# A change to a kernel

A Trainium2 kernel in raw Bass. Each change is traced through the code before it is run; then its result is given, and at the end why.

## The inputs

From the reference program:

~~~python
D_MODEL = 1024
BATCH = 1
SEQ = 512
DEPTH = 2
CHUNK = 64
N_MIXERS = 2
N_LAYERS_A = (DEPTH + 1) // 2
N_LAYERS_B = DEPTH // 2
EPS = 1e-6
DN_HEADS = 8
DN_DK = 128
DN_DV = 128
DN_CONV = 4
DN_QK = DN_HEADS * DN_DK
DN_V = DN_HEADS * DN_DV
DN_CONV_DIM = 2 * DN_QK + DN_V
DN_IN = DN_CONV_DIM + DN_V + 2 * DN_HEADS
SW_HEADS = 16
SW_KV_HEADS = 4
SW_HEAD_DIM = 64
SW_GROUPS = SW_HEADS // SW_KV_HEADS
SW_WINDOW = 128
SW_WINDOW_CHUNKS = SW_WINDOW // CHUNK
SW_IN = (SW_HEADS + 2 * SW_KV_HEADS) * SW_HEAD_DIM
ROPE_THETA = 10000.0
D_FF = 4 * D_MODEL
PLE_DIM = 256
kernel_name = "hybrid_deltanet_swa_sink_encoder"
_drawn_inputs = setup_inputs
def setup_inputs(seed: int = 0) -> dict:
    key = jax.random.key(seed)
    ks = jax.random.split(key, 24)
    f32 = jnp.float32
    nrm = lambda k, shape, scale: jax.random.normal(k, shape, f32) * scale
    return {
        "x": nrm(ks[0], (BATCH, SEQ, D_MODEL), 1.0),
        "p": nrm(ks[1], (DEPTH, BATCH, SEQ, PLE_DIM), 1.0),
        "positions": jax.random.randint(ks[2], (BATCH, 1), 0, 4096, jnp.int32)
                     + jnp.arange(SEQ, dtype=jnp.int32)[None, :],
        "norm_mix": 1.0 + nrm(ks[3], (DEPTH, D_MODEL), 0.02),
        "norm_mlp": 1.0 + nrm(ks[4], (DEPTH, D_MODEL), 0.02),
        "norm_ple": 1.0 + nrm(ks[5], (DEPTH, D_MODEL), 0.02),
        "norm_final": 1.0 + nrm(ks[6], (D_MODEL,), 0.02),
        "dn_w_in": nrm(ks[7], (N_LAYERS_A, D_MODEL, DN_IN), D_MODEL ** -0.5),
        "dn_conv_w": nrm(ks[8], (N_LAYERS_A, DN_CONV, DN_CONV_DIM), DN_CONV ** -0.5),
        "dn_a_log": jnp.log(jax.random.uniform(ks[9], (N_LAYERS_A, DN_HEADS), f32, 1.0, 16.0)),
        "dn_dt_bias": 1.0 + nrm(ks[10], (N_LAYERS_A, DN_HEADS), 0.1),
        "dn_norm_w": 1.0 + nrm(ks[11], (N_LAYERS_A, DN_DV), 0.02),
        "dn_w_out": nrm(ks[12], (N_LAYERS_A, DN_V, D_MODEL), DN_V ** -0.5),
        "sw_w_in": nrm(ks[13], (N_LAYERS_B, D_MODEL, SW_IN), D_MODEL ** -0.5),
        "sw_b_in": nrm(ks[14], (N_LAYERS_B, SW_IN), 0.02),
        "sw_sinks": nrm(ks[15], (N_LAYERS_B, SW_HEADS), 0.5),
        "sw_w_out": nrm(ks[16], (N_LAYERS_B, SW_HEADS * SW_HEAD_DIM, D_MODEL), (SW_HEADS * SW_HEAD_DIM) ** -0.5),
        "sw_b_out": nrm(ks[17], (N_LAYERS_B, D_MODEL), 0.02),
        "mlp_w_up": nrm(ks[18], (DEPTH, D_MODEL, D_FF), D_MODEL ** -0.5),
        "mlp_w_down": nrm(ks[19], (DEPTH, D_FF, D_MODEL), D_FF ** -0.5),
        "ple_w_proj": nrm(ks[20], (DEPTH, PLE_DIM, D_MODEL), PLE_DIM ** -0.5),
        "ple_w_gate": nrm(ks[21], (DEPTH, D_MODEL, D_MODEL), D_MODEL ** -0.5),
    }
def setup_inputs(seed=0):
    import zlib
    import numpy as np
    out = dict(_drawn_inputs(seed))
    spreads = {}
    factors = {'norm_mix': 3.163,
     'norm_mlp': 2.704,
     'norm_ple': 64.0,
     'norm_final': 7.349,
     'dn_dt_bias': 43.844,
     'dn_norm_w': 5.718,
     'sw_b_in': 13.629,
     'sw_sinks': 64.0,
     'sw_b_out': 39.712,
     'dn_a_log': 5.94}
    for name, (base, spread) in spreads.items():
        noise = np.random.default_rng([zlib.crc32(name.encode()), seed]).standard_normal(out[name].shape)
        drawn = base * np.exp(spread * noise) if base else spread * noise
        out[name] = __import__('jax').numpy.asarray(drawn.astype(out[name].dtype))
    for name, factor in factors.items():
        out[name] = (out[name] * factor).astype(out[name].dtype)
    return out
~~~

## The kernel

This version passes the check below. Parts that the changes do not touch are left out, as marked.

~~~python
import math
from contextlib import ExitStack
import numpy as np
import concourse.bass as bass
from concourse import mybir
F32 = mybir.dt.float32
F32R = mybir.dt.float32r
I32 = mybir.dt.int32
ALU = mybir.AluOpType
ACT = mybir.ActivationFunctionType
AX = mybir.AxisListType.X
P = 128
D = 1024
S = 512
KT = D // P
NT = S // P
CH = 64
EPS = 1e-6
HEADS_A = 8
CONV = 4
GATE_COLS = 2 * HEADS_A
EARLY = HEADS_A - 2
HD = 64
KVH = 4
GRP = 4
HALF = HD // 2
# ... lines 27 to 32 left out
SCALE = HD ** -0.5
TWO_PI = (6.28125, 0.0019350051879882812, 3.019916050561733e-07)
def hybrid_trunk(nc, x, p, positions, norm_mix, norm_mlp, norm_ple, norm_final,
# ... lines 36 to 39 left out
    with ctx:
        def sb(name, shape, dt=F32):
            return ctx.enter_context(nc.sbuf_tensor(name, shape, dt))
        def sem(name):
            return ctx.enter_context(nc.semaphore(name))
# ... lines 45 to 49 left out
        psum = ctx.enter_context(nc.psum_tensor("psum", [P, 8, S], F32))
        bank = [psum[:, i, :] for i in range(8)]
        ropeC, ropeS = sb("ropeC", [P, S]), sb("ropeS", [P, S])
        ident = sb("ident", [P, P])
# ... lines 54 to 60 left out
        def rng(i):
            return slice(i * P, (i + 1) * P)
# ... lines 63 to 72 left out
        def load_square(sp, n, view):
            s = n % 2
            dst = wRaw[:, s, :].rearrange("p (k n) -> p k n", k=KT)
# ... lines 76 to 115 left out
        def product(o, wh, wl, xh, xl, first, last):
            nc.tensor.matmul(o, wh, xh, start=first, stop=False)
            nc.tensor.matmul(o, wl, xh, start=False, stop=False)
            return nc.tensor.matmul(o, wh, xl, start=False, stop=last)
# ... lines 120 to 124 left out
        sinks = sb("sinks", [P, KVH, GRP])
# ... lines 126 to 128 left out
        def sbd(name, shape, dt=F32):
            return dn_mem.enter_context(nc.sbuf_tensor(name, shape, dt))
# ... lines 131 to 161 left out
        def consts_sp(sp):
# ... lines 163 to 176 left out
            for j in range(GRP):
                for f in range(2):
                    src = sw_b_in[0, 0:D].rearrange("(g j f i) -> j f g i", g=KVH, j=GRP, f=2)[j:j + 1, f]
                    sp.dma_start(rowsB[R_BQ + 2 * j + f:R_BQ + 2 * j + f + 1, :].rearrange("o (g i) -> o g i", g=KVH), src).then_inc(late_in, 16)
            for f in range(2):
                src = sw_b_in[0, D:D + KVH * HD].rearrange("(o g f i) -> o f g i", o=1, g=KVH, f=2)[:, f]
# ... lines 183 to 238 left out
        def consts_pool(pool):
            g = nc.gpsimd
            def keep(view, base, pattern, cm):
                g.affine_select(out=view, in_=view, compare_op=ALU.is_ge, fill=0.0, base=base,
                                pattern=pattern, channel_multiplier=cm)
                pool.drain()
# ... lines 245 to 291 left out
        def first_tr_pe(pe):
# ... lines 293 to 302 left out
            nc.tensor.transpose(bank[4][:, 0:P], rowsA[:], ident[:]).then_inc(cols_done, 1)
# ... lines 304 to 313 left out
        def first_tr_act(act):
            act.wait_ge(cols_done, 1)
            nc.scalar.copy(colsA[:], bank[4][:, 0:R_NORMW + 1]).then_inc(cols_ok, 1)
            act.drain()
            for k in range(KT):
                act.wait_ge(x_tr, KT + k + 1)
                nc.scalar.activation(aH[:, k, :], bank[XB[k % 4]], ACT.Copy, scale=gains[:, 0, k:k + 1]).then_inc(x_hi, 1)
# ... lines 321 to 324 left out
        def first_tr_dve(dve):
            dve.wait_ge(cols_ok, 1)
            for k in range(KT):
                dve.wait_ge(x_hi, k + 1)
                nc.vector.scalar_tensor_tensor(out=aL[:, k, :], in0=bank[XB[k % 4]], scalar=gains[:, 0, k:k + 1],
                                               in1=aH[:, k, :].bitcast(F32), op0=ALU.mult, op1=ALU.subtract).then_inc(x_lo, 1)
# ... lines 331 to 344 left out
        def gates_act(act):
            act.wait_ge(const_in, N_CONST)
            nc.scalar.copy(gwH[:], gw[:]).then_inc(gw_hi, 1)
        def gates_act2(act):
            act.wait_ge(gateT_done, 1)
            nc.scalar.copy(kHatT[0:GATE_COLS, :], bank[4][0:GATE_COLS, :]).then_inc(gateT_ok, 1)
            prep_hi(act, 1, 1)
            act.wait_ge(cols_done, 2)
            nc.scalar.copy(colsB[:], bank[7][:, 0:R_BK + 2]).then_inc(cols_ok, 1)
# ... lines 354 to 360 left out
            nc.scalar.activation(gt[:, 3], gt[:, 3], ACT.Tanh, scale=0.5).then_inc(gate_e, 1)
        def gates_act3(act):
            act.wait_ge(gate_cum, 1)
            nc.scalar.activation(gate[:, :, EG_:EL_ + 1, :].rearrange("p h q t -> p q h t"), cums, ACT.Exp).then_inc(gate_e, 1)
        def gates_dve(dve):
            v = nc.vector
            dve.wait_ge(gw_hi, 1)
            v.tensor_tensor(gwL[:], gw[:], gwH[:].bitcast(F32), ALU.subtract).then_inc(gw_lo, 1)
        def gates_dve2(dve):
# ... lines 370 to 372 left out
            v.tensor_tensor(gt[:, 0], logits[:, :, HEADS_A:].rearrange("p t h -> p h t"),
                            dtB[:].unsqueeze(2).to_broadcast([P, HEADS_A, NT]), ALU.add).then_inc(gate_v, 1)
# ... lines 375 to 405 left out
        def gates_pe2(pe):
            pe.wait_ge(rope_ok, 1)
            pe.wait_ge(late_in, N_LATE)
            nc.tensor.transpose(bank[7][:, 0:P], rowsB[:], ident[:]).then_inc(cols_done, 1)
# ... lines 410 to 446 left out
        NL = len(LEVELS)
# ... lines 448 to 498 left out
        def load_dn(sp, h, j):
            for i in range(2):
                dst = wRaw[:, j, i * D:(i + 1) * D].rearrange("p (k n) -> p k n", k=KT)
                sp.dma_start(dst, dn_in_v[:, :, bass.ds(h * P + (2 * j + i) * D, P)]).then_inc(panel_in[j], PANEL_INC // 2)
# ... lines 503 to 507 left out
        def dn_out_sp(sp):
            for m in range(4):
                n = N_DNOUT + m
                sp.wait_ge(panel_lo, n - 1)
                dst = wRaw[:, n % 2, 0:EARLY * 256].rearrange("p (k n) -> p k n", k=EARLY)
                v = dn_w_out[0][0:EARLY * P, 256 * m:256 * m + 256].rearrange("(k p) n -> p k n", p=P)
                for q in range(2):
                    ks = slice(q * EARLY // 2, (q + 1) * EARLY // 2)
                    sp.dma_start(dst[:, ks, :], v[:, ks, :]).then_inc(panel_in[n % 2], PANEL_INC // 2)
# ... lines 517 to 562 left out
        def taps_act(act, h, b, first=False):
# ... lines 564 to 566 left out
            for c in range(CONV):
                last = nc.scalar.activation(taps[:, c, c:S], bank[b % 2][:, 0:S - c], ACT.Copy,
                                            scale=convW[:, CONV - 1 - c, bass.ds(b * HEADS_A + h, 1)])
# ... lines 570 to 577 left out
        def tanh_act(act, h, b):
# ... lines 579 to 581 left out
            nc.scalar.activation(tanhT, taps[:, 0, :], ACT.Tanh, scale=0.5).then_inc(tanh_ok, 1)
# ... lines 583 to 595 left out
        def z_act(act, h):
            act.wait_ge(tile_done, 4 * h + 4)
            act.wait_ge(feat_ok, 4 * h + 2)
            nc.scalar.activation(tanhT, bank[1], ACT.Tanh, scale=0.5).then_inc(tanh_ok, 1)
# ... lines 600 to 612 left out
        def dn_step_pe(pe, b, a, p, s, out0=None):
# ... lines 614 to 622 left out
            a_ = 1 - s
            def walk(n):
# ... lines 625 to 630 left out
                nc.tensor.matmul(bank[BW][:, P:2 * P], qF[s][:, rng(n)], state[:], start=True, stop=True).then_inc(ws_done, 1)
# ... lines 632 to 660 left out
            def decay():
                pe.wait_ge(gA_ok, a + 1)
                per_tile(lambda t: nc.tensor.matmul(bank[BY][:, rng(t)], gA[:, t, :], maskIncl[:], start=True, stop=True)).then_inc(dec_done, 1)
# ... lines 664 to 670 left out
            def keys_tr():
                pe.wait_ge(dec_ok, a + 1)
                per_tile(lambda t: nc.tensor.transpose(bank[BY][:, rng(t)], kF[a_][:, rng(t)], ident[:])).then_inc(ktr_done, 1)
            def base_tr():
                pe.wait_ge(x1_ok, a + 1)
                per_tile(lambda t: nc.tensor.transpose(bank[BZ][:, rng(t)], invT[:, t, :], ident[:])).then_inc(xtr_done, 1)
# ... lines 677 to 692 left out
            def inv_tr(i):
# ... lines 694 to 696 left out
                per_tile(lambda t: nc.tensor.transpose(bank[BZ][:, rng(t)], inv[:, t, :], ident[:])).then_inc(xtr_done, 1)
            def values_tr():
                pe.wait_ge(feat_ok, 4 * a + 4)
                per_tile(lambda t: nc.tensor.transpose(bank[BZ][:, rng(t)], vF[:, rng(t)], ident[:])).then_inc(vtr_done, 1)
            def out_tr():
# ... lines 702 to 704 left out
                per_tile(lambda t: nc.tensor.transpose(bank[BS][:, rng(t)], oTok[:, t, :], ident[:])).then_inc(otr_done, 1)
# ... lines 706 to 759 left out
        def dn_step_act(act, b, a, p, s, n):
            c_ = nc.scalar
            def q_part(n):
# ... lines 763 to 765 left out
                c_.activation(oTok[:, n, :], bank[BW][:, P:2 * P], ACT.Copy, scale=hc[:, s, EG_, n:n + 1]).then_inc(oq_ok, 1)
            def tail(part):
# ... lines 768 to 772 left out
                else:
                    act.wait_ge(y_ok, b + 1)
                    c_.copy(bH[:, b, :], yF[:]).then_inc(yh_ok, 1)
            def inverse(i):
                act.wait_ge(xtr_done, (NL + 1) * a + i + 1)
                dst = inv if i == 0 else solT[1 - s] if i == NL else invT
                c_.copy(dst, t4(bank[BZ])).then_inc(xtr_ok, 1)
# ... lines 780 to 787 left out
            c_.activation(decT, t4(bank[BY]), ACT.Exp).then_inc(dec_ok, 1)
# ... lines 789 to 814 left out
        def dn_step_dve(dve, b, a, p, s, n, reused):
            v = nc.vector
            tt, stt = v.tensor_tensor, v.scalar_tensor_tensor
            a_ = 1 - s
# ... lines 819 to 829 left out
            def advance(n):
# ... lines 831 to 842 left out
                else:
                    dve.wait_ge(oq_ok, 3 * b + n)
                    tt(oTok[:, n, :], oTok[:, n, :], bank[BO][:, P:2 * P], ALU.add).then_inc(o_ok, 1)
            def tail(part):
# ... lines 847 to 856 left out
                elif part == 1:
# ... lines 858 to 861 left out
                    tt(oTok[:], oTok[:], bc(os4[:, 3, :]), ALU.mult).then_inc(on_ok, 1)
# ... lines 863 to 865 left out
                else:
                    dve.wait_ge(yh_ok, b + 1)
                    tt(bL[:, b, :], yF[:], bH[:, b, :].bitcast(F32), ALU.subtract).then_inc(yl_ok, 1)
            def masked(i):
                dve.wait_ge(t_done, NL * a + i + 1)
                tt(tMask, t4(bank[BY]), bm(maskLev[:, i, :]), ALU.mult).then_inc(t_ok, 1)
            def grown(i):
                dve.wait_ge(p_done, NL * a + i + 1)
                tt(inv, inv, t4(bank[BX]), ALU.subtract).then_inc(x_ok, 1)
# ... lines 875 to 898 left out
            tt(cK[:, a_, :], kc[:, 0, :], hc[:, a_, B_, :], ALU.mult).then_inc(c_ok, 1)
# ... lines 900 to 911 left out
            tt(invT, bm(ident[:]), invT, ALU.subtract).then_inc(x1_ok, 1)
            advance(1)
            dve.wait_ge(ktr_done, a + 1)
            tt(kDec[a_], t4(bank[BY]), bc(hc[:, a_, ED_, :]), ALU.mult).then_inc(kd_ok, 1)
# ... lines 916 to 922 left out
            tt(attT[a_], t4(bank[BX]), decM, ALU.mult).then_inc(att_ok, 1)
# ... lines 924 to 934 left out
            for i in range(1, NL):
# ... lines 936 to 946 left out
                if i == VTR:
                    dve.wait_ge(vtr_done, a + 1)
                    dve.wait_ge(vs_ok, a + 1)
                    tt(vSc[:, a_], t4(bank[BZ]), bc(kc[:, 1, :]), ALU.mult).then_inc(vs_tok, 1)
# ... lines 951 to 1035 left out
        acc = sb("acc", [P, KT, S])
        pleT = sb("pleT", [P, KT, S])
        mlp_mem = ExitStack()
        mlp_mem.__enter__()
        def sbm(name, shape, dt=F32):
            return mlp_mem.enter_context(nc.sbuf_tensor(name, shape, dt))
# ... lines 1042 to 1050 left out
        next_lo = sem("next_lo")
# ... lines 1052 to 1072 left out
        def next_act(act, u, m):
# ... lines 1074 to 1076 left out
            if NEXT[u] is None:
                nc.scalar.activation(sqT[:, m % 2, :], hT[:, m, :], ACT.Square).then_inc(sq_done, 1)
                nc.scalar.activation(acc[:, m, :], hT[:, m, :], ACT.Copy, scale=gains[:, u + 1, m:m + 1]).then_inc(next_hi, 1)
                return
            nc.scalar.activation(NEXT[u][0][:, m, :], hT[:, m, :], ACT.Copy, scale=gains[:, u + 1, m:m + 1]).then_inc(next_hi, 1)
            nc.scalar.activation(sqT[:, m % 2, :], hT[:, m, :], ACT.Square).then_inc(sq_done, 1)
        def next_dve(dve, u, m):
# ... lines 1084 to 1086 left out
            nc.vector.scalar_tensor_tensor(out=NEXT[u][1][:, m, :], in0=hT[:, m, :], scalar=gains[:, u + 1, m:m + 1],
                                           in1=NEXT[u][0][:, m, :].bitcast(F32), op0=ALU.mult, op1=ALU.subtract).then_inc(next_lo, 1)
# ... lines 1089 to 1105 left out
        def norm_dve(dve, u):
# ... lines 1107 to 1115 left out
            nc.vector.tensor_tensor(diag[:], ident[:].unsqueeze(1).to_broadcast([P, NT, P]),
                                    rCol.unsqueeze(2).to_broadcast([P, NT, P]), ALU.mult).then_inc(n_diag, 1)
# ... lines 1118 to 1120 left out
        def norm_act(act, u):
            act.wait_ge(n_bc, u + 1)
            nc.scalar.copy(rBC[:], bank[7]).then_inc(n_ok, 1)
# ... lines 1124 to 1153 left out
        def dn_last_pe(pe):
            pe.wait_ge(panel_lo, N_DNLAST + 1)
            s = N_DNLAST % 2
            def part(m, k):
# ... lines 1158 to 1164 left out
            for m in range(4):
                part(m, 1).then_inc(tile_done, 1)
            for m in range(4, KT):
                pe.wait_ge(res_ok, m - 3)
                part(m, 0)
                part(m, 1).then_inc(tile_done, 1)
# ... lines 1171 to 1184 left out
        def up_pe(pe, i, g, n0, u, X, Y, first):
            for m in range(KT):
# ... lines 1187 to 1192 left out
                for k in range(KT):
                    if m == 0 and first:
                        pe.wait_ge(next_lo, 8 * u - 8 + k + 1)
                    c = panel_tile(s, k, m % 2)
                    last = product(bank[m % 2], wH[:, s, c], wL[:, s, c], X[0][:, k, :], X[1][:, k, :], k == 0, k == KT - 1)
                last.then_inc(tile_done, 1)
        def down_pe(pe, i, g, n0, u, Y):
            for m in range(KT):
# ... lines 1201 to 1206 left out
                for k in range(KT):
# ... lines 1208 to 1210 left out
                    last = product(bank[4 + m % 2], wH[:, s, c], wL[:, s, c], Y[0][:, k, :], Y[1][:, k, :], k == 0, k == KT - 1)
# ... lines 1212 to 1228 left out
        def up_dve(dve, i, g, n0, Y, extra):
            for m in range(KT):
# ... lines 1231 to 1236 left out
                nc.vector.tensor_tensor(Y[1][:, m, :], hid2[:, m % 2, :], Y[0][:, m, :].bitcast(F32), ALU.subtract).then_inc(hid_lo, 1)
        def down_dve(dve, i, g, n0, u, last, extra):
            for m in range(KT):
# ... lines 1240 to 1242 left out
                nc.vector.tensor_tensor(acc[:, m, :], bank[4 + m % 2], acc[:, m, :], ALU.add).then_inc(down_read, 1)
                if last:
                    dve.drain()
                    nc.vector.tensor_tensor(acc[:, m, :], acc[:, m, :], rSq[:], ALU.mult)
                    dve.drain()
                    nc.vector.tensor_tensor(hT[:, m, :], acc[:, m, :], hT[:, m, :], ALU.add).then_inc(res_ok, 1)
# ... lines 1249 to 1253 left out
        def mlp_pool(pool, i, u):
            nc.gpsimd.memset(acc[:], 0.0).then_inc(acc_zero, 1)
# ... lines 1256 to 1294 left out
        def mlp_sp(sp, i, n0):
            up, down = mlp_w_up[i], mlp_w_down[i]
            with sp.Fori(0, GROUPS) as g:
# ... lines 1298 to 1304 left out
                for j in range(4):
                    n = n0 + 8 * g + 4 + j
                    sp.wait_ge(panel_lo, n - 1)
                    for q in range(2):
                        v = down[bass.ds(g * D + q * S, S), 256 * j:256 * j + 256].rearrange("(k p) n -> p k n", p=P)
# ... lines 1310 to 1313 left out
        def ple_in_pe(pe, i):
            pe.wait_ge(p_in, 16 * (i + 1))
            for c in range(2):
                for t in range(NT):
                    last = nc.tensor.transpose(bank[2 + c][:, rng(t)], pTok[:, t, rng(c)], ident[:])
                last.then_inc(ptr_done, 1)
        def ple_in_act(act, i):
            for c in range(2):
                act.wait_ge(ptr_done, 2 * i + c + 1)
                nc.scalar.copy(pH[:, c, :], bank[2 + c]).then_inc(p_hi, 1)
        def ple_in_dve(dve, i):
            for c in range(2):
                dve.wait_ge(p_hi, 2 * i + c + 1)
                nc.vector.tensor_tensor(pL[:, c, :], bank[2 + c], pH[:, c, :].bitcast(F32), ALU.subtract).then_inc(p_lo, 1)
        def ple_pe(pe, i, n0, u, X):
            pe.wait_ge(panel_lo, n0 + 1)
            pe.wait_ge(p_lo, 2 * i + 2)
            for m in range(KT):
                if m >= 4:
                    pe.wait_ge(ple_ok, 8 * i + m - 3)
                for k in range(2):
                    c = slice(k * D + m * P, k * D + m * P + P)
                    last = product(bank[m % 4], wH[:, n0 % 2, c], wL[:, n0 % 2, c], pH[:, k, :], pL[:, k, :], k == 0, k == 1)
                last.then_inc(tile_done, 1)
            norm_pe_sum(pe, u - 1)
            for m in range(KT):
# ... lines 1340 to 1344 left out
                for k in range(KT):
                    if m == 0:
                        pe.wait_ge(next_lo, 8 * u - 8 + k + 1)
                    c = panel_tile(0, k, m % 2)
                    last = product(bank[4 + m % 2], wH[:, n % 2, c], wL[:, n % 2, c], X[0][:, k, :], X[1][:, k, :], k == 0, k == KT - 1)
# ... lines 1350 to 1352 left out
        def ple_act(act, i, n0, u):
            for m in range(KT):
# ... lines 1355 to 1357 left out
                nc.scalar.copy(pleT[:, m, :], bank[m % 4]).then_inc(ple_ok, 1)
            norm_act(act, u - 1)
            for m in range(KT):
# ... lines 1361 to 1363 left out
                nc.scalar.activation(gB2[:, m % 2, :], gA2[:, m % 2, :], ACT.Tanh, scale=0.5).then_inc(gate_th, 1)
# ... lines 1365 to 1367 left out
        def ple_dve(dve, i, n0, u):
            prep_lo(dve, n0 + 1, (n0 + 1) % 2)
            norm_dve(dve, u - 1)
            def finish(m):
                dve.wait_ge(gate_th, 8 * i + m + 1)
                dve.wait_ge(ple_ok, 8 * i + m + 1)
                nc.vector.scalar_tensor_tensor(out=pleT[:, m, :], in0=gB2[:, m % 2, :], scalar=1.0, in1=pleT[:, m, :],
                                               op0=ALU.add, op1=ALU.mult)
                dve.drain()
                nc.vector.scalar_tensor_tensor(out=hT[:, m, :], in0=pleT[:, m, :], scalar=0.5, in1=hT[:, m, :],
# ... lines 1378 to 1384 left out
                nc.vector.tensor_tensor(gA2[:, m % 2, :], bank[4 + m % 2], rBC[:], ALU.mult).then_inc(gate_in, 1)
                finish(m)
                if m:
                    next_dve(dve, u, m - 1)
            next_dve(dve, u, KT - 1)
        def ple_sp(sp, i, n0):
            v = ple_w_proj[i].rearrange("(k p) n -> p k n", p=P)
            dst = wRaw[:, n0 % 2, :].rearrange("p (k n) -> p k n", k=2)
            sp.wait_ge(panel_lo, n0 - 1)
            for q in range(2):
                sp.dma_start(dst[:, q, :], v[:, q, :]).then_inc(panel_in[n0 % 2], PANEL_INC // 2)
            for j in range(4):
                sp.wait_ge(panel_lo, n0 + j)
# ... lines 1398 to 1415 stand in the diff
        mx_ok = sem("mx_ok")
# ... lines 1417 to 1428 stand in the diff
            v = sw_w_in[0][:, 0:D].rearrange("(k p) (g j c) -> p j g k c", p=P, g=KVH, j=GRP)
            dst = wRaw[:, n % 2, :].rearrange("p (k g c) -> p k g c", k=KT, g=KVH)
            for g in range(KVH):
                sp.dma_start(dst[:, :, g], v[:, j, g]).then_inc(panel_in[n % 2], PANEL_INC // KVH)
        def load_mixer_out(sp, j):
            n = N_SWOUT + j
            dst = wRaw[:, n % 2, :].rearrange("p (a j n) -> p a j n", a=2, j=GRP)
            src = sw_w_out[0][:, 256 * j:256 * j + 256].rearrange("(a r j d) n -> a r d j n", a=2, r=2, j=GRP)
# ... lines 1437 to 1450 stand in the diff
                if 1 <= j <= GRP:
                    load_rotary(sp, j - 1)
# ... lines 1453 to 1465 stand in the diff
        def att_pe(pe, u, X):
            n0 = N_SW
            for j in range(GRP + 1):
                n = n0 + j
                pe.wait_ge(panel_lo, n + 1)
                for f in range(2):
                    if j:
                        pe.wait_ge(qk_t, 2 * j - 1 + f)
                    for k in range(KT):
                        if j == 0 and f == 0:
                            pe.wait_ge(next_lo, 8 * u - 8 + k + 1)
                        wv = [w[:, n % 2, panel_tile(0, k, f)] for w in (wH, wL)]
                        last = product(bank[f], wv[0], wv[1], X[0][:, k, :], X[1][:, k, :], k == 0, k == KT - 1)
                    last.then_inc(tile_done, 1)
                    if j == 0 and f == 0:
                        norm_pe_sum(pe, u - 1)
                if j == 0:
                    norm_pe_bc(pe, u - 1)
            n = n0 + GRP + 1
            pe.wait_ge(panel_lo, n + 1)
            for t in range(NT):
                for k in range(KT):
                    w = [w_[:, n % 2, k * 256:(k + 1) * 256] for w_ in (wH, wL)]
                    o = bank[2 + t // 2][:, (t % 2) * 256:(t % 2) * 256 + 256]
                    nc.tensor.matmul(o, X[0][:, k, rng(t)], w[0], start=(k == 0), stop=False)
                    nc.tensor.matmul(o, X[1][:, k, rng(t)], w[0], start=False, stop=False)
                    last = nc.tensor.matmul(o, X[0][:, k, rng(t)], w[1], start=False, stop=(k == KT - 1))
# ... lines 1493 to 1540 stand in the diff
            values(ATB - 1)
        def att_act(act, u, O):
            n0 = N_SW
            for j in range(GRP + 1):
                prep_hi(act, n0 + j + 1, (n0 + j + 1) % 2)
                if j == 0:
                    norm_act(act, u - 1)
# ... lines 1548 to 1586 stand in the diff
                    prep_hi(act, N_SWOUT, N_SWOUT % 2)
            for i in range(ATB - 2, ATB):
                out_hi(i)
        def att_dve(dve, u, O):
            v = nc.vector
            n0 = N_SW
            tt, st = v.tensor_tensor, v.scalar_tensor_tensor
            for j in range(GRP + 1):
                prep_lo(dve, n0 + j + 1, (n0 + j + 1) % 2)
                if j == 0:
                    norm_dve(dve, u - 1)
                dve.drain()
                if j == 0:
# ... lines 1600 to 1602 left out
                for f, tf in enumerate((t1, t2)):
                    dve.wait_ge(tile_done, tiles_before(n0 + j) + f + 1)
                    tt(tf, bank[f], rBC[:], ALU.mult).then_inc(qk_t, 1)
                dve.drain()
                b1, b2 = colsB[:, r0:r0 + 1], colsB[:, r0 + 1:r0 + 2]
                if j:
                    dve.wait_ge(qk_lo, 2 * j)
                st(out=rot[0], in0=t1, scalar=b1, in1=ropeC[:], op0=ALU.add, op1=ALU.mult)
                st(out=rot[1], in0=t2, scalar=b2, in1=ropeS[:], op0=ALU.add, op1=ALU.mult)
                st(out=rot[2], in0=t2, scalar=b2, in1=ropeC[:], op0=ALU.add, op1=ALU.mult)
                st(out=rot[3], in0=t1, scalar=b1, in1=ropeS[:], op0=ALU.add, op1=ALU.mult)
                dve.drain()
                tt(rot[0], rot[0], rot[1], ALU.subtract).then_inc(qk_r, 1)
                tt(rot[2], rot[2], rot[3], ALU.add).then_inc(qk_r, 1)
# ... lines 1617 to 1624 stand in the diff
                   in1=vBias[:], op0=ALU.mult, op1=ALU.add).then_inc(v_ok, 1)
# ... lines 1626 to 1648 stand in the diff
                mx = mxs[:, i % 2]
                dve.wait_ge(ex_ok, i + 1)
                tt(mx[:, 0, :], mx[:, 4, :], mx[:, 5, :], ALU.add)
# ... lines 1652 to 1663 stand in the diff
                    prep_lo(dve, N_SWOUT, N_SWOUT % 2)
# ... lines 1665 to 1675 stand in the diff
        def final_pe(pe):
            def part(src, i):
                for t in range(NT):
                    last = nc.tensor.matmul(bank[7][:, 3 * t + i:3 * t + i + 1], src[:, rng(t)], ones[:, 0:1], start=True, stop=True)
                return last
            def turn_back(i):
                t, hf = i // 2, i % 2
                if i >= 6:
                    pe.wait_ge(fout_ok[i % 2], 1)
                for k in range(4):
                    last = nc.tensor.transpose(bank[i % 6][:, rng(k)], acc[:, 4 * hf + k, rng(t)], ident[:])
                last.then_inc(ftr_done, 1)
            pe.wait_ge(sq_used, 8 * 5 + 6)
            part(sqSum, 0)
            pe.wait_ge(sq_done, 8 * 5 + 7)
            part(sqT[:, 0, :], 1)
            pe.wait_ge(sq_done, 8 * 5 + 8)
            part(sqT[:, 1, :], 2).then_inc(n_sum, 1)
# ... lines 1694 to 1696 left out
        def final_act(act):
            act.wait_ge(n_r, 6)
            for i in range(0, 2 * NT, 2):
                act.wait_ge(ftr_done, i + 1)
                nc.scalar.activation(pleT[:, i, :], bank[i % 6], ACT.Copy, scale=rCol[:, i // 2:i // 2 + 1]).then_inc(fout_ok[0], 1)
        def final_dve(dve):
            for i in range(1, 2 * NT, 2):
                dve.wait_ge(ftr_done, i + 1)
                nc.vector.tensor_scalar(pleT[:, i, :], bank[i % 6], rCol[:, i // 2:i // 2 + 1], None, ALU.mult).then_inc(fout_ok[1], 1)
        def final_sp(sp):
            for i in range(2 * NT):
                t, hf = i // 2, i % 2
                sp.wait_ge(fout_ok[hf], t + 1)
                sp.dma_start(out_v[t * P:(t + 1) * P, hf * S:(hf + 1) * S], pleT[:, i, :]).then_inc(out_done, 16)
# ... lines 1711 to 1779 left out
        def _(pe):
# ... lines 1781 to 1788 left out
            out_pe(pe, N_SWOUT, 3, X_A, lambda e, k: e.wait_ge(o_lo, 2 * NT))
# ... lines 1790 to 1795 left out
def kernel(**inputs):
# ... lines 1797 to 1806 left out
    args.append(nc.dram_tensor("out_0", (1, S, D), F32, kind="ExternalOutput").ap())
# ... lines 1808 to 1810 left out
~~~

## The check

Each version is built for the chip and then run in the instruction-level simulator with its race detector on. The run must end, and the outputs must be finite and agree with the reference within bounds. A version can fail by a data race, a semaphore race, a deadlock, NaN or inf, wrong values, a read of memory that it has not written, or a refusal by the build. The simulator fills memory that was never written with NaN and refuses most reads of bytes that still belong to an earlier tile.

## Change 1, to the kernel above

~~~diff
--- before.py
+++ after.py
@@ -1398,18 +1398,23 @@
                 load_square(sp, n0 + 1 + j, square_panel(ple_w_gate[i], 0, 256 * j))
         mlp_mem.close()
         qkHi, qkLo = [[a[:, 2 * i:2 * i + 2, :] for i in range(4)] for a in (aH, aL)]
-        qS = sb("qS", [P, GRP, 2, 2, S], F32R)
-        kS = sb("kS", [P, 2, 2, S], F32R)
+        qS = sb("qS", [P, 2, 2, 2, S // CH, 2, CH], F32R)
+        kS = sb("kS", [P, 4 * S + 2 * P], F32R)
+        sinks2 = sb("sinks2", [P, KVH, 2, 2])
         vT = pleT[:, 0:2, :].rearrange("p a b -> p (a b)").rearrange("p (t c) -> p t c", t=NT)
-        probs = [acc[:, 2 * i:2 * i + 2, :].rearrange("p a b -> p (a b)").rearrange("p (j k) -> p j k", j=GRP) for i in range(2)]
-        probsT = [acc[:, 4 + 2 * i:6 + 2 * i, :] for i in range(2)]
+        vMix = pleT[:, 2:4, :].rearrange("p a b -> p (a b)").rearrange("p (t c) -> p t c", t=NT)
+        probs = [acc[:, i, :].rearrange("p (e k) -> p e k", e=GRP) for i in range(2)]
+        probsT = [acc[:, 4 + i, :] for i in range(2)]
         t1, t2, rot = pleT[:, 2, :], pleT[:, 3, :], [pleT[:, 4 + i, :] for i in range(4)]
         mxs = sqSum[:, 0:12 * GRP].rearrange("p (s a j) -> p s a j", s=2, a=6)
         qk_t = sem("qk_t")
         qk_r = sem("qk_r")
         qk_hi = sem("qk_hi")
         qk_lo = sem("qk_lo")
-        qk_moved = [sem("qk_moved0"), sem("qk_moved1")]
+        hi_moved = [sem("hi_moved0"), sem("hi_moved1")]
+        lo_moved = [sem("lo_moved0"), sem("lo_moved1")]
+        k_hi_moved = [sem("k_hi_moved0"), sem("k_hi_moved1")]
+        k_lo_moved = [sem("k_lo_moved0"), sem("k_lo_moved1")]
         v_ok = sem("v_ok")
         sc_done = sem("sc_done")
         sc_read = sem("sc_read")
@@ -1417,12 +1422,11 @@
         ex_ok = sem("ex_ok")
         pr_ok = sem("pr_ok")
         ptr2_done = sem("ptr2_done")
-        pt_ok = sem("pt_ok")
-        pt_ok2 = sem("pt_ok2")
+        pt_ok = [sem("pt_ok0"), sem("pt_ok1")]
+        vm_ok = sem("vm_ok")
         pv_done = sem("pv_done")
         o_hi = sem("o_hi")
         o_lo = sem("o_lo")
-        pz_ok = sem("pz_ok")
         ATB = NT * KVH
         def load_rotary(sp, j):
             n = N_SW + 1 + j
@@ -1437,14 +1441,20 @@
             for a in range(2):
                 for r in range(2):
                     sp.dma_start(dst[r * HD:(r + 1) * HD, a], src[a, r]).then_inc(panel_in[n % 2], PANEL_INC // 4)
-        def stack(sp, j, f):
-            sp.wait_ge(qk_lo, 2 * j + f + 1)
-            for i, part in enumerate((qkHi, qkLo)):
-                for g in range(KVH):
-                    src = part[j % 4][g * HALF:(g + 1) * HALF, f, :].bitcast(F32)
-                    r = (g // 2) * HD + f * HALF
-                    dst = qS[r:r + HALF, j - 1, g % 2, i, :] if j else kS[r:r + HALF, g % 2, i, :]
-                    sp.dma_start(dst.bitcast(F32), src).then_inc(qk_moved[f], 16)
+        def stack(queue, j, f, i):
+            ready, part, moved = ((qk_hi, qkHi, hi_moved if j else k_hi_moved), (qk_lo, qkLo, lo_moved if j else k_lo_moved))[i]
+            queue.wait_ge(ready, 2 * j + f + 1)
+            for g in range(KVH):
+                src = part[j % 4][g * HALF:(g + 1) * HALF, f, :].bitcast(F32)
+                r = (g // 2) * HD + f * HALF
+                if j:
+                    dst = qS[r:r + HALF, (j - 1) // 2, g % 2, i, :, (j - 1) % 2, :]
+                    queue.dma_start(dst.bitcast(F32), src.rearrange("p (n c) -> p n c", c=CH)).then_inc(moved[f], 16)
+                    continue
+                c0 = (2 * (g % 2) + i) * S
+                for odd in range(2):
+                    dst = kS[r:r + HALF, c0 + odd * S // 2:c0 + (odd + 1) * S // 2].rearrange("p (m c) -> p m c", c=CH)
+                    queue.dma_start(dst.bitcast(F32), src.rearrange("p (m o c) -> p m o c", o=2, c=CH)[:, :, odd]).then_inc(moved[f], 16)
         def att_sp(sp):
             for j in range(GRP + 2):
                 sp.wait_ge(panel_lo, N_SW + j - 1)
@@ -1453,13 +1463,13 @@
                 else:
                     load_square(sp, N_SW + j, square_panel(sw_w_in[0], 0, D + (256 if j else 0)))
                 if j in (2, 3):
-                    stack(sp, 0, j - 2)
+                    stack(sp, 0, j - 2, 0)
                 elif j >= 4:
                     for f in range(2):
-                        stack(sp, j - 3, f)
+                        stack(sp, j - 3, f, 0)
             for j in range(3, GRP + 1):
                 for f in range(2):
-                    stack(sp, j, f)
+                    stack(sp, j, f, 0)
             for j in range(4):
                 sp.wait_ge(panel_lo, N_SWOUT + j - 1)
                 load_mixer_out(sp, j)
@@ -1493,48 +1503,51 @@
                 if t % 2:
                     last.then_inc(tile_done, 1)
             for f in range(2):
-                pe.wait_ge(qk_moved[f], 16 * 8 * (GRP + 1))
+                pe.wait_ge(k_hi_moved[f], 16 * KVH * 2)
+                pe.wait_ge(k_lo_moved[f], 16 * KVH * 2)
+                pe.wait_ge(hi_moved[f], 16 * KVH * GRP)
+                pe.wait_ge(lo_moved[f], 16 * KVH * GRP)
             pe.wait_ge(v_ok, NT)
             def scores(i):
                 t, g = i // KVH, i % KVH
-                if i >= 2:
-                    pe.wait_ge(sc_read, i - 1)
-                for j in range(GRP):
-                    c0, k0 = (0, (t - 1) * P) if t else (P, 0)
-                    o = psum[:, 2 * (i % 2) + j // 2, (j % 2) * 256 + c0:(j % 2) * 256 + 256]
-                    rows = slice((g // 2) * HD, (g // 2 + 1) * HD)
-                    q = [qS[rows, j, g % 2, part, rng(t)] for part in range(2)]
-                    k = [kS[rows, g % 2, part, k0:(t + 1) * P] for part in range(2)]
-                    last = product(o, q[0], q[1], k[0], k[1], True, True)
+                if i >= 4:
+                    pe.wait_ge(sc_read, i - 3)
+                rows = slice((g // 2) * HD, (g // 2 + 1) * HD)
+                for c in range(2):
+                    apart = S // 2 if c else S // 2 - CH
+                    nk = 2 if c or t else 1
+                    for jp in range(2):
+                        o = bank[i % 4][:, (2 * c + jp) * P:(2 * c + jp) * P + nk * CH].rearrange("p (a k) -> p a k", a=nk)
+                        q = [qS[rows, jp, g % 2, part, 2 * t + c].rearrange("p r c -> p (r c)") for part in range(2)]
+                        k = [kS[rows, (2 * (g % 2) + part) * S + t * CH:(2 * (g % 2) + part) * S + t * CH + 2 * apart]
+                             .rearrange("p (a k) -> p a k", a=2)[:, 0:nk, 0:CH] for part in range(2)]
+                        last = product(o, q[0], q[1], k[0], k[1], True, True)
                 last.then_inc(sc_done, 1)
-            scores(0)
             def values(i):
                 t, g = i // KVH, i % KVH
-                pe.wait_ge(pt_ok2, i + 1)
-                if t:
-                    pe.wait_ge(pt_ok, i - KVH + 1)
+                pe.wait_ge(pt_ok[i % 2], i // 2 + 1)
                 if g % 2 == 0 and i >= 4:
                     pe.wait_ge(o_lo, i // 2 - 1)
                 o = bank[6 + i // 2 % 2][(g % 2) * HD:(g % 2 + 1) * HD]
+                d = slice(g * HD, (g + 1) * HD)
                 if t:
-                    nc.tensor.matmul(o, vT[:, t - 1, g * HD:(g + 1) * HD], probsT[i % 2][:, 0, :], start=True, stop=False)
-                nc.tensor.matmul(o, vT[:, t, g * HD:(g + 1) * HD], probsT[i % 2][:, 1, :], start=(t == 0), stop=True).then_inc(pv_done, 1)
+                    pe.wait_ge(vm_ok, t)
+                    nc.tensor.matmul(o[:, 0:2 * P], vMix[:, t, d], probsT[i % 2][:, 0:2 * P], start=True, stop=True)
+                else:
+                    nc.tensor.matmul(o[:, 0:2 * P], vT[0:CH, 0, d], probsT[i % 2][0:CH, 0:2 * P], start=True, stop=True)
+                nc.tensor.matmul(o[:, 2 * P:4 * P], vT[:, t, d], probsT[i % 2][:, 2 * P:4 * P], start=True, stop=True).then_inc(pv_done, 1)
+            scores(0)
             scores(1)
             for i in range(ATB):
-                t, g = i // KVH, i % KVH
+                t = i // KVH
                 if i + 2 < ATB:
                     scores(i + 2)
                 pe.wait_ge(pr_ok, i + 1)
-                if t:
-                    if i > KVH:
-                        pe.wait_ge(pt_ok, i - KVH)
-                    for j in range(GRP):
-                        last = nc.tensor.transpose(bank[4][:, rng(j)], probs[i % 2][:, j, rng(0)], ident[:])
-                    last.then_inc(ptr2_done, 1)
-                if i:
-                    pe.wait_ge(pt_ok2, i)
-                for j in range(GRP):
-                    last = nc.tensor.transpose(bank[5][:, rng(j)], probs[i % 2][:, j, rng(1)], ident[:])
+                if i >= 2:
+                    pe.wait_ge(pt_ok[i % 2], i // 2)
+                for e in range(GRP):
+                    nk = P if t or e >= 2 else CH
+                    last = nc.tensor.transpose(bank[4 + i % 2][0:nk, rng(e)], probs[i % 2][:, e, 0:nk], ident[:])
                 last.then_inc(ptr2_done, 1)
                 if i:
                     values(i - 1)
@@ -1548,39 +1561,42 @@
                 for f in range(2):
                     act.wait_ge(qk_r, 2 * j + f + 1)
                     if j >= 4:
-                        act.wait_ge(qk_moved[f], 16 * 8 * (j - 3))
+                        act.wait_ge(k_hi_moved[f], 16 * KVH * 2)
                     nc.scalar.copy(qkHi[j % 4][:, f, :], rot[2 * f]).then_inc(qk_hi, 1)
+                for f in range(2):
+                    stack(act, j, f, 1)
             a_ = nc.scalar
             def exps(i):
                 t, mx = i // KVH, mxs[:, i % 2]
                 act.wait_ge(mx_ok, i + 1)
                 if i >= 2:
-                    act.wait_ge(ptr2_done, (i - 1) + max(0, i - 1 - KVH))
-                elif i == 0:
-                    act.wait_ge(pz_ok, 1)
-                for j in range(GRP):
-                    src = psum[:, 2 * (i % 2) + j // 2, (j % 2) * 256:(j % 2) * 256 + 256]
-                    for a in range(2):
-                        rows = slice(a * CH, (a + 1) * CH)
-                        ks = slice(P if t == 0 and a == 0 else CH + a * CH, 3 * CH + a * CH)
-                        last = a_.activation(probs[i % 2][rows, j, ks], src[rows, ks], ACT.Exp, bias=mx[rows, 3, j:j + 1],
-                                             scale=SCALE, accum_out=mx[rows, 4, j:j + 1])
+                    act.wait_ge(ptr2_done, i - 1)
+                for e in range(GRP):
+                    nk = P if t or e >= 2 else CH
+                    last = a_.activation(probs[i % 2][:, e, 0:nk], bank[i % 4][:, e * P:e * P + nk], ACT.Exp, bias=mx[:, 3, e:e + 1],
+                                         scale=SCALE, accum_out=mx[:, 4, e:e + 1])
                 last.then_inc(sc_read, 1)
                 a_.activation(mx[:, 5, :], mx[:, 2, :], ACT.Exp).then_inc(ex_ok, 1)
+            def keep(i):
+                act.wait_ge(ptr2_done, i + 1)
+                if i < KVH:
+                    a_.copy(probsT[i % 2][0:CH, 0:2 * P], bank[4 + i % 2][0:CH, 0:2 * P])
+                    a_.copy(probsT[i % 2][:, 2 * P:], bank[4 + i % 2][:, 2 * P:]).then_inc(pt_ok[0], 1)
+                else:
+                    a_.copy(probsT[i % 2], bank[4 + i % 2]).then_inc(pt_ok[0], 1)
             def out_hi(i):
                 t, g = i // KVH, i % KVH
                 if g % 2:
                     act.wait_ge(pv_done, i + 1)
                     a = g // 2
-                    a_.copy(O[0][:, GRP * a:GRP * a + GRP, rng(t)], bank[6 + i // 2 % 2].rearrange("p (j q) -> p j q", j=GRP)).then_inc(o_hi, 1)
+                    a_.copy(O[0][:, GRP * a:GRP * a + GRP, rng(t)].rearrange("p j (c q) -> p j c q", c=2),
+                            bank[6 + i // 2 % 2].rearrange("p (c j q) -> p j c q", c=2, j=GRP)).then_inc(o_hi, 1)
             exps(0)
             for i in range(ATB):
-                t = i // KVH
                 if i + 1 < ATB:
                     exps(i + 1)
-                if t:
-                    act.wait_ge(ptr2_done, i + 1 + i - KVH)
-                    a_.copy(probsT[i % 2][:, 0, :], bank[4]).then_inc(pt_ok, 1)
+                if i % 2 == 0:
+                    keep(i)
                 if i >= 2:
                     out_hi(i - 2)
                 if i == KVH:
@@ -1617,8 +1633,12 @@
                 for f in range(2):
                     dve.wait_ge(qk_hi, 2 * j + f + 1)
                     if j >= 4:
-                        dve.wait_ge(qk_moved[f], 16 * 8 * (j - 3))
+                        dve.wait_ge(k_lo_moved[f], 16 * KVH * 2)
                     tt(qkLo[j % 4][:, f, :], rot[2 * f], qkHi[j % 4][:, f, :].bitcast(F32), ALU.subtract).then_inc(qk_lo, 1)
+            for a in range(2):
+                rows = slice(a * CH, (a + 1) * CH)
+                for c in range(2):
+                    v.tensor_copy(sinks2[rows, :, c, :], sinks[rows].rearrange("p g (b r) -> p g b r", r=2)[:, :, :, a])
             for t in range(NT):
                 dve.wait_ge(tile_done, tiles_before(n0 + GRP + 1) + t // 2 + 1)
                 st(out=vT[:, t, :], in0=bank[2 + t // 2][:, (t % 2) * 256:(t % 2) * 256 + 256], scalar=rCol[:, t:t + 1],
@@ -1626,23 +1646,24 @@
             def maxima(i):
                 t, g, mx = i // KVH, i % KVH, mxs[:, i % 2]
                 dve.wait_ge(sc_done, i + 1)
-                src = psum[:, 2 * (i % 2):2 * (i % 2) + 2, :].rearrange("p b (j k) -> p (b j) k", j=2)
-                for a in range(2):
-                    rows = slice(a * CH, (a + 1) * CH)
-                    ks = slice(P if t == 0 and a == 0 else CH + a * CH, 3 * CH + a * CH)
-                    v.tensor_reduce(mx[rows, 0, :], src[rows, :, ks], AX, ALU.max)
+                src = bank[i % 4].rearrange("p (e k) -> p e k", e=GRP)
+                if t:
+                    v.tensor_reduce(mx[:, 0, :], src, AX, ALU.max)
+                else:
+                    v.tensor_reduce(mx[:, 0, 0:2], src[:, 0:2, 0:CH], AX, ALU.max)
+                    v.tensor_reduce(mx[:, 0, 2:4], src[:, 2:4], AX, ALU.max)
                 dve.drain()
-                st(out=mx[:, 1, :], in0=mx[:, 0, :], scalar=SCALE, in1=sinks[:, g, :], op0=ALU.mult, op1=ALU.max)
+                st(out=mx[:, 1, :], in0=mx[:, 0, :], scalar=SCALE, in1=sinks2[:, g].rearrange("p c b -> p (c b)"), op0=ALU.mult, op1=ALU.max)
                 dve.drain()
-                tt(mx[:, 2, :], sinks[:, g, :], mx[:, 1, :], ALU.subtract)
+                tt(mx[:, 2, :], sinks2[:, g].rearrange("p c b -> p (c b)"), mx[:, 1, :], ALU.subtract)
                 v.tensor_scalar(mx[:, 3, :], mx[:, 1, :], -1.0, None, ALU.mult).then_inc(mx_ok, 1)
             def out_lo(i):
                 t, g = i // KVH, i % KVH
                 if g % 2:
                     a = g // 2
                     dve.wait_ge(o_hi, i // 2 + 1)
-                    tt(O[1][:, GRP * a:GRP * a + GRP, rng(t)], bank[6 + i // 2 % 2].rearrange("p (j q) -> p j q", j=GRP),
-                       O[0][:, GRP * a:GRP * a + GRP, rng(t)].bitcast(F32), ALU.subtract).then_inc(o_lo, 1)
+                    hi, lo = (o[:, GRP * a:GRP * a + GRP, rng(t)].rearrange("p j (c q) -> p j c q", c=2) for o in O)
+                    tt(lo, bank[6 + i // 2 % 2].rearrange("p (c j q) -> p j c q", c=2, j=GRP), hi.bitcast(F32), ALU.subtract).then_inc(o_lo, 1)
             maxima(0)
             maxima(1)
             for i in range(ATB):
@@ -1652,12 +1673,21 @@
                 dve.drain()
                 v.reciprocal(mx[:, 1, :], mx[:, 0, :])
                 dve.drain()
-                tt(probs[i % 2], probs[i % 2], mx[:, 1, :].unsqueeze(2).to_broadcast([P, GRP, 256]), ALU.mult).then_inc(pr_ok, 1)
+                if i < KVH:
+                    tt(probs[i % 2][:, 0:2, 0:CH], probs[i % 2][:, 0:2, 0:CH], mx[:, 1, 0:2].unsqueeze(2).to_broadcast([P, 2, CH]), ALU.mult)
+                    tt(probs[i % 2][:, 2:4], probs[i % 2][:, 2:4], mx[:, 1, 2:4].unsqueeze(2).to_broadcast([P, 2, P]), ALU.mult).then_inc(pr_ok, 1)
+                else:
+                    tt(probs[i % 2], probs[i % 2], mx[:, 1, :].unsqueeze(2).to_broadcast([P, GRP, P]), ALU.mult).then_inc(pr_ok, 1)
                 if i + 2 < ATB:
                     dve.drain()
                     maxima(i + 2)
-                dve.wait_ge(ptr2_done, i + 1 + max(0, i + 1 - KVH))
-                v.tensor_copy(probsT[i % 2][:, 1, :], bank[5]).then_inc(pt_ok2, 1)
+                if i % 2:
+                    dve.wait_ge(ptr2_done, i + 1)
+                    if i < KVH:
+                        v.tensor_copy(probsT[1][0:CH, 0:2 * P], bank[5][0:CH, 0:2 * P])
+                        v.tensor_copy(probsT[1][:, 2 * P:], bank[5][:, 2 * P:]).then_inc(pt_ok[1], 1)
+                    else:
+                        v.tensor_copy(probsT[1], bank[5]).then_inc(pt_ok[1], 1)
                 if i >= 2:
                     out_lo(i - 2)
                 if i == KVH:
@@ -1665,11 +1695,10 @@
             for i in range(ATB - 2, ATB):
                 out_lo(i)
         def att_pool(pool):
-            pool.wait_ge(next_lo, 24)
-            for i in range(2):
-                nc.gpsimd.memset(probs[i], 0.0)
-            pool.drain()
-            pool.sem_inc(pz_ok, 1)
+            for t in range(1, NT):
+                pool.wait_ge(v_ok, t + 1)
+                nc.gpsimd.tensor_copy(vMix[0:CH, t, :], vT[0:CH, t, :])
+                nc.gpsimd.tensor_copy(vMix[CH:P, t, :], vT[CH:P, t - 1, :]).then_inc(vm_ok, 1)
         out_v = out[0]
         ftr_done = sem("ftr_done")
         fout_ok = [sem("fout_ok0"), sem("fout_ok1")]
~~~

### Trace

**Step 1. Hunks.**
- Allocation: `qS` becomes [P,2,2,2,8,2,64], `kS` a flat 2304 columns, `sinks2` is new. `vMix` lies on `pleT[:,2:4]`. `probs` shrink to `acc[:,0]`/`acc[:,1]`, `probsT` to `acc[:,4]`/`acc[:,5]`. Four semaphore pairs replace `qk_moved`.
- `pt_ok` becomes a pair, `vm_ok` is new, `pt_ok2` and `pz_ok` go.
- `stack` takes queue, j, f and i. SP moves the hi part, ACT the lo part.
- `att_pe`: new waits, scores in bank i%4, transposes in bank 4+i%2, values in banks 6/7.
- `att_act`: DMA issue, `exps`, `keep`, permuted `out_hi`.
- `att_dve`: `k_lo_moved`, `sinks2`, `maxima`, scaling, odd copies, permuted `out_lo`.
- `att_pool`: memsets replaced by copies into `vMix`.

**Step 2. Shapes and bytes of the new tensors.** `qS` was 4·2·2·512 = 8192 floats and is now 2·2·2·8·2·64 = 8192. `kS` goes from 2048 to 2304 floats, and `sinks2` adds 16. Growth is 1088 bytes per partition. The total cannot be formed, because most allocations are left out.

**Step 3. Do the DMAs put keys and queries where `scores` reads them?** For j=3, `(j - 1) // 2` = 1 and `(j - 1) % 2` = 0, so head 2 is pair 1, r 0. The source is [32,8,64], the destination [32,8,64] with chunk step 128. For keys, "(m o c)" with o=2 gives [32,4,64] per parity: even chunks at c0+64m, odd ones at c0+256+64m. At t=2, c=0, `apart` is 192: the base 128 is chunk 4, and 128+192 = 320 = 256+64 is chunk 3. For c=1, 128+256 = 384 is chunk 5. The old slices gave half 0 keys 64..192 (chunks 2t-1, 2t) and half 1 keys 128..256 (chunks 2t, 2t+1), the same sets. The largest slice end is 1536+192+512 = 2240, below 2304. The last column read is below 2048, so the padding is never read. At t=0, c=0, nk=1 reads chunk 0 only.

**Step 4. Move counts.** Keys: 4 g times 2 parities per f and part is 8 DMAs, 128, equal to `16 * KVH * 2`. Queries: 4 g times 4 j is 16 DMAs, 256, equal to `16 * KVH * GRP`. Every wait is for the full total of its semaphore, so partial completions of several DMAs cannot fake it. Each semaphore has one issuing queue. Slot 0 is rewritten at j=4: ACT waits `k_hi_moved[f]`, DVE waits `k_lo_moved[f]`, the key moves out of that slot.

**Step 5. Can the ACT-issued moves block?** At j=0 ACT copies both f, then waits `qk_lo` 1 and 2. DVE produces these after `qk_hi` 1 and 2, already issued. DVE's next `prep_lo` needs ACT's next `prep_hi`, but its current trip does not. SP at index 2 loads panel N_SW+2 before waiting `qk_hi` 1. At index 4 it waits `qk_hi` 4, from ACT trip 1, whose panel N_SW+2 is loaded. At j=4 ACT needs panel N_SW+5, loaded at SP index 5 before `stack(sp, 2, …)`. No cycle.

**Step 6. Score banks.** Banks 0 and 1 were read by DVE for the projections; PE's full move waits follow those reads through `qk_r`. Banks 2 and 3 held the values; `v_ok` NT covers them. `scores(4)` waits `sc_read` 1, which is exps(0), itself after `mx_ok` 1, so both readers of bank 0 are finished. `scores(15)` waits 12, exps(11), bank 3. Each product closes before the next start in that bank, so the clearing of written bits harms no open sum. A bank receives one row half per i.

**Step 7. Softmax layout.** Output partition is r·64+q, column block e=2c+jp, head 2jp+r. `sinks2[rows a, g, c, b]` takes sink 2b+a, which agrees. Its writes are separated from the read by the `dve.drain()` inside `maxima(0)`. At t=0, reduce, exp, scaling and transpose all limit e=0,1 to 64 columns. Does the lost zeroing leave NaN in use? The transposes read `probs[i % 2][:, e, 0:nk]`, `values` reads `probsT[0:CH, 0:2P]`, and `keep` writes just that. For t≥1 all 512 columns are written first. The unwritten corners are never touched.

**Step 8. `vMix`.** Rows 0..63 are chunk 2t, rows 64..127 chunk 2t-1, in the order of the c=0 keys. Does it destroy `t1`/`t2`? Pool's first write follows `v_ok` 2, which DVE posts after its last projection trip with drains. `vm_ok` is on the second copy only. The Trainium skill says each core takes N+1 after its share of N and that completion needs all eight cores, idle ones answering too, so the second increment covers the first copy. PE waits `vm_ok` t before `vMix[:, t]`: 1 for t=1, 3 for t=3. The copies stay in their own partitions, in SBUF.

**Step 9. Transposes and `probsT`, first, middle and last trips.** i=0: `keep(0)` waits `ptr2_done` 1, posts `pt_ok[0]`=1. i=1: DVE copies bank 5, posts `pt_ok[1]`=1; PE values(0) needs the former. i=2: transposes into bank 4 wait `pt_ok[0]`≥1. `keep(2)` overwrites `probsT[0]` after transposes(2), which PE issues after values(0); matmuls complete in order. i=8: transposes wait 4, set by keep(6). i=15: values(15) waits `pt_ok[1]`≥8, the eighth odd copy. Both ends agree, and each semaphore has one producer. `exps(i)` waits `ptr2_done` i-1, that is transposes(i-2), before rewriting `probs`.

**Step 10. Progress.** ACT at i first runs exps(i+1), needing maxima(i+1), which DVE did in trip i-1. DVE's maxima(i+2) needs scores(i+2), which opens PE trip i and needs only exps(i-2). values(4) runs in PE trip 5 and waits `o_lo` 1, from DVE trip 3. The loops advance.

**Step 11. Output permutation.** The value column is c·256+j·64+q, and `"p (c j q) -> p j c q"` matches O's view. Three free dims fit the three 3-D patterns of tensor_tensor. ACT reads first; DVE waits `o_hi`, so bank 6/7 accesses do not collide. O overlaying `qkHi`/`qkLo` is safe, as PE waited for all moves.

**Step 12. Removed Pool wait.** ACT's first write to `acc[:,0]` follows `mx_ok` from DVE, the last user of `acc`. The next `acc` memset in `mlp_pool` is guarded, if at all, in left-out lines; the old `att_pool` likewise finished long before attention ended.

**Step 13. Forecast.** No fault was found. The riskiest new access is PE's read of `vMix`, laid over `t1`/`t2`, closed by `pe.wait_ge(vm_ok, t)` and Pool's `v_ok` wait. Residual risk is unseen space totals and the overlay of closed MLP memory. A pass is expected.

Verdict before the run: it passes the check (chance of passing: 84 in 100).

### Result

The version passed the check. It also gave the right result on a Trainium2 chip.

## Why change 1 passed

A near version failed with a semaphore race:

~~~text
SemaphoreRace: DVE (I-3997) waits for semaphore $211 lo_moved0 >= 128, which can be met by Activation (I-2001) (incremented it to 16), Activation (I-2002) (incremented it to 32), Activation (I-2003) (incremented it to 48), Activation (I-2004) (incremented it to 64), Activation (I-2005) (incremented it to 80), Activation (I-2006) (incremented it to 96), Activation (I-2007) (incremented it to 112), Activation (I-2008) (incremented it to 128) and also by Activation (I-2045) (incremented it to 208), Activation (I-2046) (incremented it to 224), Activation (I-2047) (incremented it to 240), Activation (I-2048) (incremented it to 256), Activation (I-2063) (incremented it to 272), Activation (I-2064) [cut]
~~~

From that version to this one:

~~~diff
--- before.py
+++ after.py
@@ -1414,4 +1414,6 @@
         hi_moved = [sem("hi_moved0"), sem("hi_moved1")]
         lo_moved = [sem("lo_moved0"), sem("lo_moved1")]
+        k_hi_moved = [sem("k_hi_moved0"), sem("k_hi_moved1")]
+        k_lo_moved = [sem("k_lo_moved0"), sem("k_lo_moved1")]
         v_ok = sem("v_ok")
         sc_done = sem("sc_done")
@@ -1441,5 +1443,5 @@
                     sp.dma_start(dst[r * HD:(r + 1) * HD, a], src[a, r]).then_inc(panel_in[n % 2], PANEL_INC // 4)
         def stack(queue, j, f, i):
-            ready, part, moved = ((qk_hi, qkHi, hi_moved), (qk_lo, qkLo, lo_moved))[i]
+            ready, part, moved = ((qk_hi, qkHi, hi_moved if j else k_hi_moved), (qk_lo, qkLo, lo_moved if j else k_lo_moved))[i]
             queue.wait_ge(ready, 2 * j + f + 1)
             for g in range(KVH):
@@ -1502,6 +1504,8 @@
                     last.then_inc(tile_done, 1)
             for f in range(2):
-                pe.wait_ge(hi_moved[f], 16 * KVH * (GRP + 2))
-                pe.wait_ge(lo_moved[f], 16 * KVH * (GRP + 2))
+                pe.wait_ge(k_hi_moved[f], 16 * KVH * 2)
+                pe.wait_ge(k_lo_moved[f], 16 * KVH * 2)
+                pe.wait_ge(hi_moved[f], 16 * KVH * GRP)
+                pe.wait_ge(lo_moved[f], 16 * KVH * GRP)
             pe.wait_ge(v_ok, NT)
             def scores(i):
@@ -1558,5 +1562,5 @@
                     act.wait_ge(qk_r, 2 * j + f + 1)
                     if j >= 4:
-                        act.wait_ge(hi_moved[f], 16 * KVH * 2)
+                        act.wait_ge(k_hi_moved[f], 16 * KVH * 2)
                     nc.scalar.copy(qkHi[j % 4][:, f, :], rot[2 * f]).then_inc(qk_hi, 1)
                 for f in range(2):
@@ -1630,5 +1634,5 @@
                     dve.wait_ge(qk_hi, 2 * j + f + 1)
                     if j >= 4:
-                        dve.wait_ge(lo_moved[f], 16 * KVH * 2)
+                        dve.wait_ge(k_lo_moved[f], 16 * KVH * 2)
                     tt(qkLo[j % 4][:, f, :], rot[2 * f], qkHi[j % 4][:, f, :].bitcast(F32), ALU.subtract).then_inc(qk_lo, 1)
             for a in range(2):
~~~

The place most easily broken is the reuse of split slot 0 at j=4. Slot 0 still holds the key parts until their moves finish, while later query moves are issued on the same queues. In this version the reuse waits, `act.wait_ge(k_hi_moved[f], 16 * KVH * 2)` and `dve.wait_ge(k_lo_moved[f], 16 * KVH * 2)`, name semaphores that only the j=0 call of `stack` increments: 4 g times 2 parities, 8 DMAs, 128 in all. The wait asks for the full total, so no other increment can meet it.

The near version put key and query moves on one pair per part. Its message shows DVE waiting for `lo_moved0 >= 128`, reached by Activation I-2001 to I-2008, and "also by" I-2045 to I-2048 and later, which raise the count from 192 to 256, and on. Those are query moves, in groups of four, on the same semaphore. The selection `lo_moved if j else k_lo_moved` is the line that removes them. The DMA page gives the ground on the chip: DMAs in flight have no completion order across the DMA engines, and a later DMA's early engine increments can fill a partial count. PE's query waits ask for 256, again the full total, 4 g times 4 j.

The trace in hindsight. The forecast was right. Step 4 decided it: it counted 128 and 256 and noted that "Every wait is for the full total of its semaphore", which is the property the near version lacked. Step 8's reading that `vm_ok` on the second copy covers the first rests partly on inference from the per-core order; the simulator run passed, and the chip run gave the right result, which does not prove the order on every schedule. Step 2 left the space total open; the build accepted it. Step 12 left the guard of the next `acc` memset to unseen lines; the run with the race detector reported nothing there.

To carry over. When moves of two kinds are split over queues and a buffer is reused after only the first kind, check that the reuse wait asks for the full total of a semaphore no later DMA increments, unless each later increment is ordered after the wait or after the increments that the wait counts.
